# A change to a kernel

A Trainium2 kernel in raw Bass. Each change is traced through the code before it is run; then its result is given, and at the end why.

## The inputs

From the reference program:

~~~python
D_MODEL = 1024
BATCH = 1
SEQ = 512
DEPTH = 2
N_MIXERS = 2
N_RET_LAYERS = (DEPTH + 1) // 2
N_CONV_LAYERS = DEPTH // 2
RET_HEADS = 4
RET_DK = 256
RET_DV = 512
RET_QK = RET_HEADS * RET_DK
RET_V = RET_HEADS * RET_DV
RET_IN = 2 * RET_QK + 2 * RET_V
RET_CHUNK = 128
ROPE_BASE = 10000.0
CONV_WIDTH = 31
MOE_GROUPS = 4
MOE_EXPERTS_PER_GROUP = 8
MOE_EXPERTS = MOE_GROUPS * MOE_EXPERTS_PER_GROUP
MOE_TOPK = 2
MOE_FF = 512
MOE_BLOCK = 128
NORM_EPS = 1e-6
kernel_name = "hybrid_retention_conformer_hmoe"
_drawn_inputs = setup_inputs
def setup_inputs(seed: int = 0) -> dict:
    key = jax.random.key(seed)
    ks = iter(jax.random.split(key, 32))
    D = D_MODEL
    f32 = jnp.float32
    def nrm(shape, scale):
        return jax.random.normal(next(ks), shape, f32) * scale
    x = jax.random.normal(next(ks), (BATCH, SEQ, D), f32)
    offs = jax.random.randint(next(ks), (BATCH, 1), 0, 1024, dtype=jnp.int32)
    positions = (jnp.arange(SEQ, dtype=jnp.int32)[None, :] + offs).astype(jnp.int32)
    return {
        "x": x,
        "positions": positions,
        "norm_mix_g": 1.0 + nrm((DEPTH, D), 0.01),
        "norm_ffn_g": 1.0 + nrm((DEPTH, D), 0.01),
        "ret_w_in": nrm((N_RET_LAYERS, D, RET_IN), D ** -0.5),
        "ret_head_g": 1.0 + nrm((N_RET_LAYERS, RET_V), 0.01),
        "ret_w_out": nrm((N_RET_LAYERS, RET_V, D), RET_V ** -0.5),
        "conv_w_pw1": nrm((N_CONV_LAYERS, D, 2 * D), D ** -0.5),
        "conv_b_pw1": nrm((N_CONV_LAYERS, 2 * D), 0.01),
        "conv_w_dw": nrm((N_CONV_LAYERS, CONV_WIDTH, D), CONV_WIDTH ** -0.5),
        "conv_b_dw": nrm((N_CONV_LAYERS, D), 0.01),
        "conv_ln_g": 1.0 + nrm((N_CONV_LAYERS, D), 0.01),
        "conv_ln_b": nrm((N_CONV_LAYERS, D), 0.01),
        "conv_w_pw2": nrm((N_CONV_LAYERS, D, D), D ** -0.5),
        "conv_b_pw2": nrm((N_CONV_LAYERS, D), 0.01),
        "moe_w_rg": nrm((DEPTH, D, MOE_GROUPS), D ** -0.5),
        "moe_b_rg": nrm((DEPTH, MOE_GROUPS), 0.01),
        "moe_w_re": nrm((DEPTH, D, MOE_EXPERTS), D ** -0.5),
        "moe_b_re": nrm((DEPTH, MOE_EXPERTS), 0.01),
        "moe_w_gate": nrm((DEPTH, MOE_EXPERTS, D, MOE_FF), D ** -0.5),
        "moe_w_up": nrm((DEPTH, MOE_EXPERTS, D, MOE_FF), D ** -0.5),
        "moe_w_down": nrm((DEPTH, MOE_EXPERTS, MOE_FF, D), MOE_FF ** -0.5),
        "final_norm_g": 1.0 + nrm((D,), 0.01),
    }
def setup_inputs(seed=0):
    import zlib
    import numpy as np
    out = dict(_drawn_inputs(seed))
    spreads = {}
    factors = {'ret_head_g': 12.794,
     'conv_b_pw1': 3.908,
     'conv_b_dw': 3.539,
     'conv_ln_g': 33.315,
     'conv_ln_b': 32.31,
     'conv_b_pw2': 21.432,
     'moe_b_rg': 15.118,
     'final_norm_g': 32.057,
     'norm_ffn_g': 5.572,
     'moe_b_re': 4.593}
    for name, (base, spread) in spreads.items():
        noise = np.random.default_rng([zlib.crc32(name.encode()), seed]).standard_normal(out[name].shape)
        drawn = base * np.exp(spread * noise) if base else spread * noise
        out[name] = jnp.asarray(drawn.astype(out[name].dtype))
    for name, factor in factors.items():
        out[name] = (out[name] * factor).astype(out[name].dtype)
    return out
~~~

## The kernel

This version passes the check below. Parts that the changes do not touch are left out, as marked.

~~~python
from contextlib import ExitStack
import numpy as np
import concourse.bass as bass
from concourse import mybir
ALU = mybir.AluOpType
ACT = mybir.ActivationFunctionType
F32 = mybir.dt.float32
F32R = mybir.dt.float32r
I32 = mybir.dt.int32
U32 = mybir.dt.uint32
AX = mybir.AxisListType.X
P = 128
S = 512
D = 1024
NT = S // P
KT = D // P
HEADS, DK, DV = 4, 256, 512
QK, RV = HEADS * DK, HEADS * DV
WIDTH = 31
PAD = WIDTH - 1
NG, NPG = 4, 8
NE = NG * NPG
FF = 512
NL = 2
EPS = 1e-6
BLK = 32
QW = D // 4
GRP = 8
NBLK = 72
BIG = 1.0e6
FAR = 1.0e30
SLOT = 4096
NSLOT = 6
NWT = 4
TILES = 8
C_ID, C_TRI, C_ONE, C_IOTA, C_MOD = 0, 128, 256, 384, 456
C_INV, C_QOFF, C_REV4, C_REV32, C_A = 584, 585, 586, 590, 622
C_EYE, NCONST = 630, 662
G_MIX, G_FFN, G_HEAD, B_PW1, B_DW, LN_G, LN_B, W_DW = 0, 16, 32, 48, 64, 72, 80, 88
NPAR = W_DW + KT * WIDTH
DEPTH = 3
LOOPED = NE // DEPTH * DEPTH
ROUNDS = 2
HELD = (15, 13)
DIAGS = 16
TWO_PI = 6.283185307179586
PI = 3.1415925
ROUND = 12582912.0
TURN = (6.28125, 0.0019350051879882812, 3.0199159819567e-07)
class Link:
    def __init__(self, eng, sem):
        self.eng, self.sem, self.n = eng, sem, 0
    def sent(self, ins):
        ins.then_inc(self.sem, 1)
        self.n = self.n + 1
    def wait(self):
        self.eng.wait_ge(self.sem, self.n)
    def done(self, ins):
        self.sent(ins)
        self.wait()
def program(nc, x_in, pos_in, const_in, decay_in, par_in, w_qk, w_v, w_g, w_out, w_pw1, w_pw2, b_pw2,
            w_router, b_router, w_gu0, w_gu1, w_down, g_final, tok_in, out):
    with ExitStack() as ctx:
        def sb(name, shape, dt=F32):
            return ctx.enter_context(nc.sbuf_tensor(name, shape, dt))
        def sem(name):
            return ctx.enter_context(nc.semaphore(name))
        def sems(name, n):
            return [sem(f"{name}{i}") for i in range(n)]
        def next_tensor():
            return -(-nc.sbuf_base // 32) * 32
        ps = ctx.enter_context(nc.psum_tensor("ps", [P, 8, 512], F32))
# ... lines 73 to 76 left out
        hT = sb("hT", [P, KT, S])
# ... lines 78 to 82 left out
        area_c = sb("area_c", [P, 6144])
        trig_at = next_tensor()
        trig = sb("trig", [P, 2, S])
        const = sb("const", [P, NCONST])
        par = sb("par", [P, NPAR])
        wr = sb("wr", [P, NL, KT, NG + NE])
# ... lines 89 to 95 left out
        coef = sb("coef", [P, 3, 8])
        wts_hi = sb("wts_hi", [P, 8], F32R)
        wts = sb("wts", [P, 8])
        pos = sb("pos", [P, 2 * NT])
# ... lines 100 to 106 left out
        def over(name, shape, under, words):
            return nc.alloc_sbuf_tensor_at(name, shape, F32R, offset=under + 4 * words)
# ... lines 109 to 114 left out
        route_at = 4096
        onehot_r = over("onehot_r", [P, (NT * 2 + 1) * NE], area_c_at, route_at + 1152)
        slot_hot_r = over("slot_hot_r", [P, 8, P], trig_at, 0)
        block_hot_r = over("block_hot_r", [P, 3, 8, NBLK], area_c_at, route_at)
# ... lines 119 to 121 left out
        ident = const[:, C_ID:C_ID + P]
# ... lines 123 to 137 left out
        uT = area_b[:, :].rearrange("p (c s) -> p c s", c=KT)
        qT = area_c[:, 0:1024].rearrange("p (d s) -> p d s", d=2)
        kT = area_c[:, 1024:2048].rearrange("p (d s) -> p d s", d=2)
        tmp = area_c[:, 2048:4096].rearrange("p (d s) -> p d s", d=4)
        ang, turns, low, wrap = (tmp[:, n, :] for n in range(4))
        sin, cos = trig[:, 0, :], trig[:, 1, :]
        decay = area_c[:, 4096:6144].rearrange("p (h s) -> p h s", h=HEADS)
        z = area_c[:, 0:4096].rearrange("p (c s) -> p c s", c=KT)
        sig = area_c[:, 4096:5120].rearrange("p (b s) -> p b s", b=2)
        ln_root, ln_scale = sig[:, 0, :], sig[:, 1, :]
        z_sum = area_c[:, 5120:5632]
        held = [z[:, 4:8, :], ring[:, 2, 0:2048].rearrange("p (c s) -> p c s", c=4)]
        z_squares = area_a[:, :].rearrange("p (c s) -> p c s", c=KT)
        room = area_c[:, route_at:route_at + 2048]
        logitsT = area_c[0:NG + NE, route_at:route_at + S]
        logits = room[:, 512:656].rearrange("p (i e) -> p i e", i=NT)
        le = room[:, 656:784].rearrange("p (i e) -> p i e", i=NT)
        eq = room[:, 784:912].rearrange("p (i e) -> p i e", i=NT)
        block_hot = room[:, 1152:1728].rearrange("p (j b) -> p j b", j=8)
        work = room[:, 0:256].rearrange("p (j e) -> p j e", j=8)
        group_hot = room[:, 1768:1784].rearrange("p (i g) -> p i g", i=NT)
        pick, best, second, gate = (room[:, 1784 + 4 * n:1788 + 4 * n] for n in range(4))
        rank, base = room[:, 1800:1808], room[:, 1808:1816]
        ranki, blki = room[:, 1816:1824].bitcast(I32), room[:, 1824:1832].bitcast(I32)
        count, blocks, upto = room[:, 1832:1864].bitcast(I32), room[:, 1864:1896], room[:, 1896:1928]
        places = [ring[:, n, :] for n in range(NSLOT)] + \
            [area_c[:, 0:SLOT], area_b[:, 0:SLOT], hT[:, :, :].rearrange("p k s -> p (k s)")]
        gfin = bias_2[:, :]
        tok_number = trig[:, 0, :]
        slot_loaded = sems("slot_loaded", 3 * DEPTH)
        x_loaded = sems("x_loaded", NT)
        const_loaded = sem("const_loaded")
        decay_loaded = sem("decay_loaded")
        par_loaded = sem("par_loaded")
# ... lines 172 to 196 left out
        sig_ready, u_ready, z_ready, mean_mm, centred, squared, var_mm, lnroot_ready, zn_ready, \
            zh_ready, pw2_mm, x2_added, pad_zero, dve_conv = (
                sem(n) for n in ("sig_ready", "u_ready", "z_ready", "mean_mm", "centred", "squared", "var_mm",
                                 "lnroot_ready", "zn_ready", "zh_ready", "pw2_mm", "x2_added", "pad_zero",
                                 "dve_conv"))
        def both(name):
            return sems(name, NL)
        wts_ready, rstd_ready, logitT_ready, logitT_mm, logit_mm, exp_arg, exp_ready, onehot_ready, rank_mm, cum_ready, spread_ready, idx_mm, idx_ready = (
            both(n) for n in ("wts_ready", "rstd_ready", "logitT_ready", "logitT_mm", "logit_mm", "exp_arg", "exp_ready", "onehot_ready", "rank_mm", "cum_ready",
                              "spread_ready", "idx_mm", "idx_ready"))
        hot_step, rows_known, pick_mm, staged = (both(n) for n in ("hot_step", "rows_known", "pick_mm", "staged"))
        tok_loaded, slot_known, tok_hot, y_split, y_rounded, first_mm, second_mm, added = (
            both(n) for n in ("tok_loaded", "slot_known", "tok_hot", "y_split", "y_rounded", "first_mm", "second_mm", "added"))
        gu_half = both("gu_half")
        t1_mm, hgT_ready, gu_mm, silu_ready, act_ready, t2_mm, aT_ready, y_mm = (
            both(n) for n in ("t1_mm", "hgT_ready", "gu_mm", "silu_ready", "act_ready", "t2_mm", "aT_ready", "y_mm"))
        after_ret = [64, 64, 64, 64, 0, 0, 0, 0, 0]
        def expert_base(l, s):
            experts = len(range(s // 3, NE, DEPTH))
            return after_ret[s] + l * (16 * experts + in_conv[s])
        slots_of = [(0, 1, 2), (3, 4, 5), (6, 7, 8)]
        in_conv = [32, 32, 16, 16, 0, 0, 0, 0, 0]
        ret_tiles = HEADS * 4 * TILES
        pw1_tiles = 4 * TILES
        def diagonal(c, n):
            return diag[:, c, n, :] if n < DIAGS else diag_more[:, (n - DIAGS) * KT + c, :]
        def tile_column(output, k):
            return (k % 4) * D + (k // 4) * 512 if output else k * 512
# ... lines 225 to 227 left out
        def _(sp):
            def load_slot(s, w):
                sp.dma_start(places[s], w).then_inc(slot_loaded[s], 16)
            qk_all, v_all, g_all, o_all = (w.rearrange("h p c -> (h p) c") for w in (w_qk, w_v, w_g, w_out))
            sp.dma_start(const[:, :], const_in).then_inc(const_loaded, 16)
            for i in range(NT):
                sp.dma_start(x[:, i, :], x_in[i * P:(i + 1) * P, :]).then_inc(x_loaded[i], 16)
            load_slot(0, w_qk[0])
            sp.dma_start(area_b[:, 0:S].bitcast(I32), pos_in.partition_broadcast(P)).then_inc(pos_loaded, 16)
            load_slot(1, w_v[0])
            sp.dma_start(decay[:, :, :], decay_in.rearrange("h p s -> p h s")).then_inc(decay_loaded, 16)
            load_slot(2, w_g[0])
            sp.dma_start(wr[:, :, :, :], w_router).then_inc(router_loaded, 16)
            sp.dma_start(bias_2[:, :], b_pw2.partition_broadcast(P)).then_inc(router_loaded, 16)
            sp.dma_start(bias_r[:, :, :].rearrange("p l e -> p (l e)"), b_router.partition_broadcast(P)) \
# ... lines 243 to 253 left out
            def first_experts(l, tiles):
                sources = [(w_gu0, 0), (w_gu1, 0), (w_down, 0), (w_gu0, 1), (w_gu1, 1), (w_down, 1)]
                for s, (w, e) in enumerate(sources):
                    if s < 4:
                        sp.wait_ge(lo_ready, tiles[s])
                    elif s == 4:
                        sp.wait_ge(tile_used, NWT + tiles[4])
                    load_slot(s, w[l, e])
            first_experts(0, [ret_tiles - n * TILES for n in (3, 2, 1, 0, 0)])
            for l in range(NL):
# ... lines 264 to 272 left out
                sp.wait_ge(idx_mm[l], 1)
                sp.dma_start(tok_number, tok_in.partition_broadcast(P)).then_inc(tok_loaded[l], 16)
                if l == 1:
                    sp.dma_start(gfin, g_final.partition_broadcast(P)).then_inc(gfin_loaded, 16)
# ... lines 277 to 329 left out
        def _(pool):
            def split_lo(n, place, s, at):
                pool.wait_ge(hi_ready, n + 1)
                nc.gpsimd.tensor_tensor(w_lo[:, place, :], ring[:, s, at:at + 512],
                                        w_hi[:, place, :].bitcast(F32), ALU.subtract).then_inc(lo_ready, 1)
# ... lines 335 to 338 left out
            for l in range(NL):
                if l == 1:
                    for n in range(pw1_tiles + 2 * TILES):
                        if n == pw1_tiles + NWT:
                            pool.wait_ge(z_ready, 2)
                            nc.gpsimd.tensor_tensor(z_sum, z[:, 0, :], z[:, 1, :], ALU.add).then_inc(z_summed, 1)
                            for c in (2, 3):
                                pool.wait_ge(z_ready, c + 1)
                                pool.wait_ge(z_summed, c - 1)
                                nc.gpsimd.tensor_tensor(z_sum, z_sum, z[:, c, :], ALU.add).then_inc(z_summed, 1)
                        split_lo(ret_tiles + n, n % NWT, n // TILES % 4, tile_column(False, n % TILES))
                pool.wait_ge(idx_ready[l], 1)
                pool.wait_ge(tok_loaded[l], 16)
                total = pool.value_load(cum[0:1, NE:NE + 1], min_val=NE, max_val=NBLK - 1)
                with pool.Fori(0, total) as t:
                    pool.wait_ge(tok_hot[l], t + 1)
                    pool.nop(nofuse=True)
                    pool.tensor_copy(slot_now[:, :], slots[:, bass.ds(t, 1)]).then_inc(slot_known[l], 1)
                    pool.wait_ge(slot_known[l], t + 1)
                    pool.wait_ge(second_mm[l], t + 1)
                    pool.nop(nofuse=True)
                    nc.gpsimd.tensor_scalar(slot_tok[:, :], tok_number, slot_now[:, 0:1], None,
                                            ALU.is_equal).then_inc(tok_hot[l], 1)
        @block.scalar
        def _(act):
            link = Link(act, act_link)
            def norm_roots(n, x_ready):
                for i in range(NT):
                    x_ready(i)
                    link.done(nc.scalar.activation(xn[:, i, :], x[:, i, :], ACT.Square, accum_out=ss[:, i:i + 1]))
                    nc.scalar.activation(rt[:, i:i + 1], ss[:, i:i + 1], ACT.Sqrt, bias=eps,
                                         scale=1.0 / D).then_inc(root_ready, 1)
            def split_hi(n, place, s, at):
                act.wait_ge(tile_used, n + 1)
                nc.scalar.copy(w_hi[:, place, :], ring[:, s, at:at + 512]).then_inc(hi_ready, 1)
            def norm_hi(n, m, gain, tiles=range(KT)):
                for k in tiles:
                    act.wait_ge(hT_mm, KT * n + k + 1)
                    nc.scalar.activation(hT_hi[:, k, :], ps[:, k, :], ACT.Copy,
                                         scale=par[:, gain + k:gain + k + 1]).then_inc(hThi_ready, 1)
            def turned_x(n):
                for k in range(0, KT, 2):
                    act.wait_ge(hT_mm, KT * n + k + 1)
                    nc.scalar.copy(hT[:, k, :], ps[:, k, :]).then_inc(hT_even, 1)
            def expert_norm(l):
                act.wait_ge(rstd_ready[l], 1)
                for i in range(NT):
                    nc.scalar.activation(xn[:, i, :], x[:, i, :], ACT.Copy, scale=rstd[:, i:i + 1]) \
                        .then_inc(xn_ready, 1)
            def expert_blocks(l):
                act.wait_ge(exp_arg[l], 1)
                nc.scalar.activation(group_exp, group_exp, ACT.Exp).then_inc(exp_ready[l], 1)
                act.wait_ge(exp_arg[l], 2)
                nc.scalar.activation(expert_exp, expert_exp, ACT.Exp).then_inc(exp_ready[l], 1)
                act.wait_ge(cum_ready[l], 1)
                total = act.value_load(cum[0:1, NE:NE + 1], min_val=NE, max_val=NBLK - 1)
                act.wait_ge(idx_ready[l], 1)
                with act.Fori(0, total) as t:
                    act.wait_ge(gu_mm[l], t + 1)
                    nc.scalar.activation(sg_e[:, :], ps[:, 2, 0:P], ACT.Silu).then_inc(silu_ready[l], 1)
                    act.wait_ge(t2_mm[l], t + 1)
                    nc.scalar.copy(aT_e[:, :], ps[:, 3, 0:P]).then_inc(aT_ready[l], 1)
                    act.wait_ge(y_mm[l], t + 1)
                    act.wait_ge(second_mm[l], t + 1)
                    nc.scalar.activation(y_hi[:, :], ps[:, 3, P:P + QW], ACT.Copy,
                                         scale=slots[:, bass.ds(t + NBLK, 1)]).then_inc(y_rounded[l], 1)
            act.dma_start(par[:, :], par_in).then_inc(par_loaded, 16)
            act.wait_ge(par_loaded, 16)
            norm_hi(0, 0, G_MIX, range(0, KT // 2))
            for h in range(HEADS):
                A, B = banks_of[h % 2]
                def split(s, first, last):
                    for k in range(first, last):
                        split_hi(4 * TILES * h + (s * TILES + k), k % NWT, s, tile_column(s == 3, k))
# ... lines 413 to 417 left out
                if h == 0:
# ... lines 419 to 423 left out
                    link.wait()
                    nc.scalar.activation(x_rt, x_ss, ACT.Sqrt, bias=eps, scale=1.0 / D).then_inc(x_root_ready, 1)
                split(0, NWT, TILES)
                if h == 0:
# ... lines 428 to 446 left out
                for i in range(NT):
# ... lines 448 to 451 left out
                    nc.scalar.activation(rt[:, i:i + 1], ss[:, i:i + 1], ACT.Sqrt, bias=x_eps[:, i:i + 1],
                                         scale=1.0 / DV).then_inc(oroot_ready, 1)
                for f in range(NT):
                    act.wait_ge(tr_mm, 4 * h + (f + 1))
                    nc.scalar.activation(oT_hi[:, f, :], ps[:, A + f, :], ACT.Copy,
                                         scale=par[:, 4 * h + G_HEAD + f:4 * h + G_HEAD + f + 1]).then_inc(oT_ready, 1)
                split(3, NWT, TILES)
            turned_x(1)
# ... lines 460 to 462 left out
            def split_conv(first, last):
                for n in range(first, last):
                    if n % TILES == 0:
                        s = n // TILES % 4
                        act.wait_ge(slot_loaded[s], expert_base(1, s) - in_conv[s] + (16 if n < pw1_tiles else 32))
                    split_hi(ret_tiles + n, n % NWT, n // TILES % 4, tile_column(False, n % TILES))
# ... lines 469 to 491 left out
            act.wait_ge(var_mm, 1)
            nc.scalar.activation(ln_root, ps[:, 3, :], ACT.Sqrt, bias=eps, scale=1.0 / D).then_inc(lnroot_ready, 1)
            for k in range(KT):
                act.wait_ge(zn_ready, k + 1)
                nc.scalar.activation(z[:, k, :], z[:, k, :], ACT.Silu, bias=par[:, LN_B + k:LN_B + k + 1],
                                     scale=par[:, LN_G + k:LN_G + k + 1]).then_inc(zh_ready, 1)
                act.wait_ge(zh_ready, k + 1)
                nc.scalar.copy(hT_hi[:, k, :], z[:, k, :]).then_inc(hThi_ready, 1)
# ... lines 500 to 507 left out
        def _(pe):
            def turn_norm(n):
                for i in range(NT):
                    pe.wait_ge(xn_ready, 4 * (n - 1) + i + 1)
                    for k in range(KT):
                        last = nc.tensor.transpose(ps[:, k, i * P:(i + 1) * P], xn[:, i, k * P:(k + 1) * P], ident)
                        if i == NT - 1:
                            last.then_inc(hT_mm, 1)
            def turn_x(added, count):
                for k in range(KT):
                    for i in range(NT):
                        if k == 0:
                            pe.wait_ge(added, count - NT)
                        elif k == KT // 2:
                            pe.wait_ge(added, count - NT + i + 1)
                        last = nc.tensor.transpose(ps[:, k, i * P:(i + 1) * P], x[:, i, k * P:(k + 1) * P], ident)
                    last.then_inc(hT_mm, 1)
            def stay_awake(bank, times):
                for _ in range(times):
                    nc.tensor.matmul(ps[:, bank, :], ident, const[:, 0:512], start=True, stop=True)
            def three(at, lhs, rhs, start, stop):
                nc.tensor.matmul(at, lhs[0], rhs[0], start=start, stop=False)
                nc.tensor.matmul(at, lhs[0], rhs[1], start=False, stop=False)
                return nc.tensor.matmul(at, lhs[1], rhs[0], start=False, stop=stop)
            def product(number, bank, weights_stand, operand=None, begin=True, last=True, tiles=range(TILES),
                        split=None, turned=None, done=None):
                tokens = operand or (hT_hi, hT_lo)
# ... lines 535 to 555 left out
            def pick_rows(l, t):
                pe.wait_ge(rows_known[l], t + 1)
                if not (isinstance(t, int) and t == 0):
                    pe.wait_ge(staged[l], t)
                for i in range(NT):
                    for g in range(4):
                        last = nc.tensor.matmul(ps[32 * g:32 * g + 32, 0, 0:QW], block_rows[:, i, :],
                                                xn[:, i, g * QW:(g + 1) * QW],
                                                start=(i == 0), stop=(i == NT - 1), tile_position=(0, 32 * g))
                last.then_inc(pick_mm[l], 1)
            def turn_block(l, t):
                pe.wait_ge(staged[l], t + 1)
                for c in range(2):
                    last = nc.tensor.transpose(ps[:, 1, c * P:(c + 1) * P], hg[:, c * P:(c + 1) * P], ident)
                last.then_inc(t1_mm[l], 1)
            def route(l):
                for k in range(KT):
                    pe.wait_ge(hT_odd if k % 2 else hT_even, 4 * l + k // 2 + 1)
                    last = nc.tensor.matmul(ps[0:NG + NE, 0, :], wr[:, l, k, :], hT[:, k, :],
                                            start=(k == 0), stop=(k == KT - 1))
                last.then_inc(logitT_mm[l], 1)
                pe.wait_ge(logitT_ready[l], 1)
                for i in range(NT):
                    last = nc.tensor.transpose(ps[:, 1, i * 64:i * 64 + NG + NE], logitsT[:, i * P:(i + 1) * P],
                                               ident[0:NG + NE, 0:NG + NE])
                last.then_inc(logit_mm[l], 1)
                stay_awake(4, 6)
                pe.wait_ge(onehot_ready[l], 1)
                nc.tensor.matmul(ps[:, 5, 0:9 * NE], counting[:, 0, :], onehot_r[:, :], start=True, stop=False)
                for j in range(8):
                    last = nc.tensor.matmul(
                        ps[:, 5, (j + 1) * NE:9 * NE].rearrange("p (r e) -> p r e", e=NE), counting[:, 1, :],
                        onehot_r[:, j * NE:(j + 1) * NE].unsqueeze(1).to_broadcast([P, 8 - j, NE]),
                        start=False, stop=(j == 7))
                last.then_inc(rank_mm[l], 1)
                stay_awake(4, 4)
                for i in range(NT):
                    pe.wait_ge(xn_ready, 4 * (2 * l) + i + 1)
                pick_rows(l, 0)
                turn_block(l, 0)
                pe.wait_ge(spread_ready[l], 1)
                for j in range(8):
                    last = nc.tensor.matmul(ps[:, 7, 0:3 * NBLK].rearrange("p (q b) -> p q b", q=3), slot_hot_r[:, j, :],
                                            block_hot_r[:, :, j, :], start=(j == 0), stop=(j == 7))
                last.then_inc(idx_mm[l], 1)
            def put_rows(half, bank, done):
                for i in range(2):
                    cols = slice((2 * half + i) * P, (2 * half + i + 1) * P)
                    for n, part in enumerate((y_hi, y_lo)):
                        for g in range(4):
                            rows = slice(32 * g, 32 * g + 32)
                            last = nc.tensor.matmul(ps[:, bank + g, i * QW:(i + 1) * QW], slot_tok[rows, cols],
                                                    part[rows, :], start=(i == 0 and n == 0), stop=(i == 1 and n == 1),
                                                    tile_position=(32 * g, 0))
                last.then_inc(done, 1)
            def one_block(l, t, turn, s_gu0, s_gu1, s_down):
# ... lines 612 to 614 left out
                for n, (s, done) in enumerate(((s_gu0, gu_half), (s_gu1, gu_mm))):
# ... lines 616 to 623 left out
                    if n == 0:
                        pe.wait_ge(y_split[l], t + 1)
                        pe.wait_ge(tok_hot[l], t + 1)
                        pe.wait_ge(added[l], 4 * t + 4)
                        put_rows(0, 4, first_mm[l])
                pick_rows(l, t + 1)
                pe.wait_ge(act_ready[l], t + 1)
                nc.tensor.transpose(ps[:, 3, 0:P], a_e[:, :], ident).then_inc(t2_mm[l], 1)
                pe.wait_ge(added[l], 4 * t + 6)
                put_rows(1, 4, second_mm[l])
                turn_block(l, t + 1)
# ... lines 635 to 642 left out
            def experts(l):
# ... lines 644 to 658 left out
                total = pe.value_load(cum[0:1, NE:NE + 1], min_val=NE, max_val=NBLK - 1)
                pe.wait_ge(y_split[l], total + 1)
                pe.wait_ge(tok_hot[l], total + 1)
                pe.wait_ge(added[l], 4 * total + 4)
                put_rows(0, 0, first_mm[l])
                put_rows(1, 4, second_mm[l])
# ... lines 665 to 678 left out
                    def tile(s):
                        return lambda k: 4 * TILES * h + (s * TILES + k)
# ... lines 681 to 727 left out
            def square(r, c):
                return slice(32 * r, 32 * r + 32), slice(32 * c, 32 * c + 32)
# ... lines 730 to 767 left out
        def _(dve):
            link = Link(dve, dve_link)
            V = nc.vector
            def scale_norm(n, tiles=range(NT)):
                for i in tiles:
                    dve.wait_ge(root_ready, 4 * (n - 1) + i + 1)
                    link.done(V.reciprocal(rstd[:, i:i + 1], rt[:, i:i + 1]))
                    if n < 4:
                        V.tensor_scalar(xn[:, i, :], x[:, i, :], rstd[:, i:i + 1], None, ALU.mult) \
                            .then_inc(xn_ready, 1)
                    else:
                        V.scalar_tensor_tensor(out=xn[:, i, :], in0=x[:, i, :], scalar=rstd[:, i:i + 1],
                                               in1=gfin[:, :], op0=ALU.mult, op1=ALU.mult).then_inc(xn_ready, 1)
            def turned_x(n):
                for k in range(1, KT, 2):
                    dve.wait_ge(hT_mm, KT * n + k + 1)
                    V.tensor_copy(hT[:, k, :], ps[:, k, :]).then_inc(hT_odd, 1)
            def expert_norm(l, n):
                dve.wait_ge(root_ready, 4 * (n - 1) + NT)
                V.reciprocal(rstd[:, :], rt[:, :]).then_inc(rstd_ready[l], 1)
            def norm_lo(n, m, gain):
                for k in range(KT):
                    dve.wait_ge(hThi_ready, KT * m + k + 1)
                    V.scalar_tensor_tensor(out=hT_lo[:, k, :], in0=ps[:, k, :], scalar=par[:, gain + k:gain + k + 1],
                                           in1=hT_hi[:, k, :].bitcast(F32), op0=ALU.mult, op1=ALU.subtract) \
                        .then_inc(hTlo_ready, 1)
            def first_max(l, scores, best, rev, n, oh, ready=None):
                shape = [P, NT, n]
                link.done(V.tensor_tensor(eq[:, :, 0:n], scores, best.unsqueeze(2).to_broadcast(shape), ALU.is_equal))
                link.done(V.tensor_tensor(eq[:, :, 0:n], eq[:, :, 0:n], rev.unsqueeze(1).to_broadcast(shape), ALU.mult))
                link.done(V.tensor_reduce(pick[:, :], eq[:, :, 0:n], AX, ALU.max))
                ins = V.tensor_tensor(oh, eq[:, :, 0:n], pick[:, :].unsqueeze(2).to_broadcast(shape), ALU.is_equal)
                if ready is None:
                    link.done(ins)
                else:
                    ins.then_inc(ready, 1)
            def know_rows(l, t):
                first = isinstance(t, int) and t == 0
                if not first:
                    dve.wait_ge(rows_known[l], t)
                    dve.wait_ge(pick_mm[l], t)
                dve.wait_ge(hot_step[l], 2 * t + 1)
                V.tensor_tensor(both_hot[:, :, :], const[:, C_MOD:C_MOD + BLK].unsqueeze(1).to_broadcast([P, 8, BLK]),
                                pos[:, :].unsqueeze(2).to_broadcast([P, 8, BLK]), ALU.is_equal) \
                    .then_inc(hot_step[l], 1)
                dve.wait_ge(hot_step[l], 2 * t + 2)
                V.tensor_tensor(block_rows[:, :, :], both_hot[:, 0:NT, :], both_hot[:, NT:2 * NT, :], ALU.add) \
                    .then_inc(rows_known[l], 1)
                V.tensor_scalar(pos[:, :], pos[:, :], -float(BLK), None, ALU.add).then_inc(hot_step[l], 1)
            def turned_block(l, t, gain):
                dve.wait_ge(t1_mm[l], t + 1)
                for c in range(2):
                    ins = V.tensor_tensor(
                        hgT[:, :, :].rearrange("p (q c) s -> p c q s", c=2)[:, c],
                        ps[:, 1, c * P:(c + 1) * P].rearrange("p (q s) -> p q s", q=4),
                        par[:, gain:gain + KT].rearrange("p (q c) -> p c q", c=2)[:, c].unsqueeze(2)
                        .to_broadcast([P, 4, BLK]), ALU.mult)
                ins.then_inc(hgT_ready[l], 1)
            def stage(l, t):
                if not (isinstance(t, int) and t == 0):
                    dve.wait_ge(t1_mm[l], t)
                dve.wait_ge(pick_mm[l], t + 1)
                V.tensor_copy(hg[:, :], ps[:, 0, 0:QW]).then_inc(staged[l], 1)
            def route(l, gain):
                dve.wait_ge(logitT_mm[l], 1)
                V.tensor_copy(logitsT, ps[0:NG + NE, 0, :]).then_inc(logitT_ready[l], 1)
                dve.wait_ge(logit_mm[l], 1)
                dve.wait_ge(rstd_ready[l], 1)
                for i in range(NT):
                    link.sent(V.scalar_tensor_tensor(out=logits[:, i, :], in0=ps[:, 1, i * 64:i * 64 + NG + NE],
                                                     scalar=rstd[:, i:i + 1], in1=bias_r[:, l, :],
                                                     op0=ALU.mult, op1=ALU.add))
                link.wait()
                lg = logits[:, :, 0:NG]
                link.done(V.tensor_reduce(best[:, :], lg, AX, ALU.max))
                V.tensor_tensor(group_exp.rearrange("p (i g) -> p i g", i=NT), lg,
                                best[:, :].unsqueeze(2).to_broadcast([P, NT, NG]), ALU.subtract) \
                    .then_inc(exp_arg[l], 1)
                first_max(l, lg, best[:, :], const[:, C_REV4:C_REV4 + NG], NG, group_hot[:, :, :])
                link.done(V.tensor_scalar(group_hot[:, :, :], group_hot[:, :, :], -1.0, FAR, ALU.add, ALU.mult))
                for i in range(NT):
# ... lines 849 to 879 left out
                link.done(V.tensor_tensor_scan(upto[:, :], blocks[:, :], blocks[:, :], 0.0, ALU.add, ALU.bypass))
                link.sent(V.tensor_copy(cum[:, 1:NE + 1], upto[:, :]))
                link.done(V.tensor_scalar(count[:, 0:1], upto[:, NE - 1:NE], -1.0, None, ALU.add))
                V.tensor_single_scalar(cum[:, NE + 1:NE + 2], count[:, 0:1], 3, ALU.arith_shift_right) \
                    .then_inc(cum_ready[l], 1)
                link.done(V.tensor_tensor(upto[:, :], upto[:, :], blocks[:, :], ALU.subtract))
                rank3 = ps[:, 5, 0:8 * NE].rearrange("p (j e) -> p j e", j=8)
                link.done(V.tensor_tensor(work[:, :, :], rank3, oh, ALU.mult))
                link.done(V.tensor_reduce(rank[:, :], work[:, :, :], AX, ALU.add))
                link.done(V.tensor_tensor(work[:, :, :], oh, upto[:, :].unsqueeze(1).to_broadcast([P, 8, NE]), ALU.mult))
                link.done(V.tensor_reduce(base[:, :], work[:, :, :], AX, ALU.add))
                V.scalar_tensor_tensor(out=pos[:, :], in0=base[:, :], scalar=float(BLK), in1=rank[:, :],
                                       op0=ALU.mult, op1=ALU.add).then_inc(hot_step[l], 1)
                know_rows(l, 0)
                link.done(V.tensor_copy(ranki[:, :], rank[:, :]))
                link.done(V.tensor_single_scalar(blki[:, :], ranki[:, :], 5, ALU.arith_shift_right))
                link.done(V.tensor_single_scalar(ranki[:, :], ranki[:, :], BLK - 1, ALU.bitwise_and))
                link.done(V.tensor_copy(rank[:, :], ranki[:, :]))
                link.done(V.tensor_tensor(base[:, :], base[:, :], blki[:, :], ALU.add))
                link.done(V.tensor_tensor(block_hot[:, :, :],
                                          const[:, C_IOTA:C_IOTA + NBLK].unsqueeze(1).to_broadcast([P, 8, NBLK]),
                                          base[:, :].unsqueeze(2).to_broadcast([P, 8, NBLK]), ALU.is_equal))
                link.sent(V.tensor_tensor(slot_hot_r[:, :, :],
                                          const[:, C_MOD:C_MOD + P].unsqueeze(1).to_broadcast([P, 8, P]),
                                          rank[:, :].unsqueeze(2).to_broadcast([P, 8, P]), ALU.is_equal))
                stage(l, 0)
                link.sent(V.tensor_tensor(block_hot_r[:, 0], block_hot[:, :, :],
                                          coef[:, 0, :].unsqueeze(2).to_broadcast([P, 8, NBLK]), ALU.mult))
                turned_block(l, 0, gain)
                link.done(V.tensor_tensor(block_hot_r[:, 1], block_hot[:, :, :],
                                          coef[:, 1, :].unsqueeze(2).to_broadcast([P, 8, NBLK]), ALU.mult))
                V.tensor_tensor(block_hot_r[:, 2], block_hot[:, :, :],
                                coef[:, 2, :].unsqueeze(2).to_broadcast([P, 8, NBLK]), ALU.mult) \
                    .then_inc(spread_ready[l], 1)
                know_rows(l, 1)
                dve.wait_ge(idx_mm[l], 1)
                link.done(V.tensor_copy(slots[:, NBLK:2 * NBLK], ps[:, 7, 2 * NBLK:3 * NBLK]))
                link.sent(V.tensor_tensor(slots[:, NBLK:2 * NBLK], slots[:, NBLK:2 * NBLK], ps[:, 7, NBLK:2 * NBLK],
                                          ALU.add))
                link.done(V.tensor_copy(slots[:, 0:NBLK], ps[:, 7, 0:NBLK]))
                V.sem_inc(idx_ready[l], 1)
                link.sent(V.tensor_scalar(y_hi[:, :], const[:, 0:QW], 0.0, None, ALU.mult))
                link.sent(V.tensor_scalar(y_lo[:, :], const[:, 0:QW], 0.0, None, ALU.mult))
                link.done(V.tensor_scalar(slot_tok[:, :], const[:, 0:S], 0.0, None, ALU.mult))
                V.sem_inc(y_split[l], 1)
                V.sem_inc(tok_hot[l], 1)
                V.sem_inc(added[l], 4)
            def add_tile(i, bank):
                return V.tensor_tensor(x[:, i, :].rearrange("p (g c) -> p g c", g=4),
                                       x[:, i, :].rearrange("p (g c) -> p g c", g=4),
                                       ps[:, bank:bank + 4, i % 2 * QW:(i % 2 + 1) * QW], ALU.add)
            def expert_blocks(l, gain, n):
                total = dve.value_load(cum[0:1, NE:NE + 1], min_val=NE, max_val=NBLK - 1)
                with dve.Fori(0, total) as t:
                    dve.wait_ge(first_mm[l], t + 1)
                    add_tile(0, 4).then_inc(added[l], 1)
                    add_tile(1, 4).then_inc(added[l], 1)
                    dve.wait_ge(silu_ready[l], t + 1)
                    V.tensor_tensor(a_e[:, :], sg_e[:, :], ps[:, 2, P:2 * P], ALU.mult).then_inc(act_ready[l], 1)
                    stage(l, t + 1)
                    dve.wait_ge(second_mm[l], t + 1)
                    add_tile(2, 4).then_inc(added[l], 1)
                    turned_block(l, t + 1, gain)
                    add_tile(3, 4).then_inc(added[l], 1)
                    dve.wait_ge(y_rounded[l], t + 1)
                    V.scalar_tensor_tensor(out=y_lo[:, :], in0=ps[:, 3, P:P + QW],
                                           scalar=slots[:, bass.ds(t + NBLK, 1)], in1=y_hi[:, :].bitcast(F32),
                                           op0=ALU.mult, op1=ALU.subtract).then_inc(y_split[l], 1)
                    know_rows(l, t + 2)
                if l == 1:
                    dve.wait_ge(gfin_loaded, 16)
                for i in range(NT):
                    if i % 2 == 0:
                        dve.wait_ge(second_mm[l] if i else first_mm[l], total + 1)
                    dve.wait_ge(added[l], 4 * total + (i + 1))
                    add_tile(i, 4 if i > 1 else 0).then_inc(combined, 1)
                    if i > 1:
# ... lines 957 to 1046 left out
            def glu(j):
                for c in (2 * j, 2 * j + 1):
                    dve.wait_ge(sig_ready, c + 1)
                    V.scalar_tensor_tensor(out=uT[:, c, PAD:PAD + S], in0=ps[:, 4 * (j % 2) + c % 2, :],
                                           scalar=par[:, B_PW1 + c:B_PW1 + c + 1], in1=sig[:, c % 2, :],
                                           op0=ALU.add, op1=ALU.mult).then_inc(u_ready, 1)
# ... lines 1053 to 1093 left out
            def scale_z(k):
                V.tensor_tensor(z[:, k, :], z[:, k, :], ln_scale, ALU.mult).then_inc(zn_ready, 1)
# ... lines 1096 to 1115 left out
_NAMES = ("x_in", "pos_in", "const_in", "decay_in", "par_in", "w_qk", "w_v", "w_g", "w_out", "w_pw1", "w_pw2", "b_pw2",
          "w_router", "b_router", "w_gu0", "w_gu1", "w_down", "g_final", "tok_in")
def shape_constants():
    c = np.zeros((P, NCONST), np.float32)
    p = np.arange(P)
    c[:, C_ID:C_ID + P] = np.eye(P)
    c[:, C_TRI:C_TRI + P] = p[:, None] < p[None, :]
    c[:, C_ONE:C_ONE + P] = 1.0
    c[:, C_IOTA:C_IOTA + NBLK] = np.arange(NBLK)
    c[:, C_MOD:C_MOD + P] = p % BLK
    c[:, C_INV] = np.float32(10000.0) ** (-np.arange(P, dtype=np.float32) / np.float32(P))
    c[:, C_QOFF] = p // BLK - 4
    c[:, C_EYE:C_EYE + BLK] = p[:, None] % BLK == np.arange(BLK)[None, :]
    c[:, C_REV4:C_REV4 + NG] = NG - np.arange(NG)
    c[:, C_REV32:C_REV32 + NE] = NE - np.arange(NE)
    for j in range(8):
        tok = (j % NT) * P + p
        c[:, C_A + j] = tok + 1
    gap = np.arange(S)[None, :] - p[:, None]
    decay = np.zeros((HEADS, P, S), np.float64)
    for h in range(HEADS):
        decay[h] = np.where(gap >= 0, (1.0 - 2.0 ** (-5.0 - h)) ** np.maximum(gap, 0), 0.0) * DK ** -0.5
    return c, decay.astype(np.float32)
def kernel(**inputs):
    import concourse.bacc as bacc
    from concourse.bass_utils import run_bass_kernel_spmd
    a = {k: np.asarray(v) for k, v in inputs.items()}
    const, decay = shape_constants()
    def columns(w):
        return w.reshape(-1, P).T
    def crossed(w):
        return w.reshape(2, 4, 4, BLK, -1).transpose(0, 2, 1, 3, 4).reshape(D, -1)
# ... lines 1148 to 1152 left out
    def slots(w):
        n = w.shape[1]
        return w.reshape(KT, P, n, 512).transpose(2, 1, 0, 3).reshape(n, P, SLOT)
    def tiled(w):
        rows, cols = w.shape[2:]
        return w.reshape(NL, NG, NPG, rows // P, P, cols).transpose(0, 2, 1, 4, 3, 5).reshape(NL, NE, P, SLOT)
# ... lines 1159 to 1175 left out
    aps = [nc.dram_tensor(n, arrays[n].shape, mybir.dt.from_np(arrays[n].dtype), kind="ExternalInput").ap()
           for n in _NAMES]
    out = nc.dram_tensor("out", (S, D), F32, kind="ExternalOutput").ap()
# ... lines 1179 to 1182 left out
~~~

## The check

Each version is built for the chip and then run in the instruction-level simulator with its race detector on. The run must end, and the outputs must be finite and agree with the reference within bounds. A version can fail by a data race, a semaphore race, a deadlock, NaN or inf, wrong values, a read of memory that it has not written, or a refusal by the build. The simulator fills memory that was never written with NaN and refuses most reads of bytes that still belong to an earlier tile.

## Change 1, to the kernel above

~~~diff
--- before.py
+++ after.py
@@ -35,7 +35,7 @@
 TILES = 8
 C_ID, C_TRI, C_ONE, C_IOTA, C_MOD = 0, 128, 256, 384, 456
 C_INV, C_QOFF, C_REV4, C_REV32, C_A = 584, 585, 586, 590, 622
-C_EYE, NCONST = 630, 662
+C_EYE, C_HALVES, NCONST = 630, 662, 698
 G_MIX, G_FFN, G_HEAD, B_PW1, B_DW, LN_G, LN_B, W_DW = 0, 16, 32, 48, 64, 72, 80, 88
 NPAR = W_DW + KT * WIDTH
 DEPTH = 3
@@ -149,7 +149,7 @@
         held = [z[:, 4:8, :], ring[:, 2, 0:2048].rearrange("p (c s) -> p c s", c=4)]
         z_squares = area_a[:, :].rearrange("p (c s) -> p c s", c=KT)
         room = area_c[:, route_at:route_at + 2048]
-        logitsT = area_c[0:NG + NE, route_at:route_at + S]
+        logitsT = area_c[0:64 + NG + NE, route_at:route_at + S]
         logits = room[:, 512:656].rearrange("p (i e) -> p i e", i=NT)
         le = room[:, 656:784].rearrange("p (i e) -> p i e", i=NT)
         eq = room[:, 784:912].rearrange("p (i e) -> p i e", i=NT)
@@ -159,6 +159,7 @@
         pick, best, second, gate = (room[:, 1784 + 4 * n:1788 + 4 * n] for n in range(4))
         rank, base = room[:, 1800:1808], room[:, 1808:1816]
         ranki, blki = room[:, 1816:1824].bitcast(I32), room[:, 1824:1832].bitcast(I32)
+        slot_of = room[:, 1728:1736].bitcast(I32)
         count, blocks, upto = room[:, 1832:1864].bitcast(I32), room[:, 1864:1896], room[:, 1896:1928]
         places = [ring[:, n, :] for n in range(NSLOT)] + \
             [area_c[:, 0:SLOT], area_b[:, 0:SLOT], hT[:, :, :].rearrange("p k s -> p (k s)")]
@@ -205,8 +206,8 @@
             both(n) for n in ("wts_ready", "rstd_ready", "logitT_ready", "logitT_mm", "logit_mm", "exp_arg", "exp_ready", "onehot_ready", "rank_mm", "cum_ready",
                               "spread_ready", "idx_mm", "idx_ready"))
         hot_step, rows_known, pick_mm, staged = (both(n) for n in ("hot_step", "rows_known", "pick_mm", "staged"))
-        tok_loaded, slot_known, tok_hot, y_split, y_rounded, first_mm, second_mm, added = (
-            both(n) for n in ("tok_loaded", "slot_known", "tok_hot", "y_split", "y_rounded", "first_mm", "second_mm", "added"))
+        blocks_hot, spread_act, rank_ready, slots_hot, tok_loaded, slot_known, tok_hot, y_split, y_rounded, first_mm, second_mm, added = (
+            both(n) for n in ("blocks_hot", "spread_act", "rank_ready", "slots_hot", "tok_loaded", "slot_known", "tok_hot", "y_split", "y_rounded", "first_mm", "second_mm", "added"))
         gu_half = both("gu_half")
         t1_mm, hgT_ready, gu_mm, silu_ready, act_ready, t2_mm, aT_ready, y_mm = (
             both(n) for n in ("t1_mm", "hgT_ready", "gu_mm", "silu_ready", "act_ready", "t2_mm", "aT_ready", "y_mm"))
@@ -347,6 +348,10 @@
                                 pool.wait_ge(z_summed, c - 1)
                                 nc.gpsimd.tensor_tensor(z_sum, z_sum, z[:, c, :], ALU.add).then_inc(z_summed, 1)
                         split_lo(ret_tiles + n, n % NWT, n // TILES % 4, tile_column(False, n % TILES))
+                pool.wait_ge(rank_ready[l], 1)
+                for j in range(8):
+                    nc.gpsimd.tensor_scalar(slot_hot_r[:, j, :], const[:, C_MOD:C_MOD + P], rank[:, j:j + 1], None,
+                                            ALU.is_equal).then_inc(slots_hot[l], 1)
                 pool.wait_ge(idx_ready[l], 1)
                 pool.wait_ge(tok_loaded[l], 16)
                 total = pool.value_load(cum[0:1, NE:NE + 1], min_val=NE, max_val=NBLK - 1)
@@ -390,6 +395,10 @@
                 nc.scalar.activation(group_exp, group_exp, ACT.Exp).then_inc(exp_ready[l], 1)
                 act.wait_ge(exp_arg[l], 2)
                 nc.scalar.activation(expert_exp, expert_exp, ACT.Exp).then_inc(exp_ready[l], 1)
+                act.wait_ge(blocks_hot[l], 1)
+                for j in range(8):
+                    nc.scalar.activation(block_hot_r[:, 1, j, :], block_hot[:, j, :], ACT.Copy,
+                                         scale=coef[:, 1, j:j + 1]).then_inc(spread_act[l], 1)
                 act.wait_ge(cum_ready[l], 1)
                 total = act.value_load(cum[0:1, NE:NE + 1], min_val=NE, max_val=NBLK - 1)
                 act.wait_ge(idx_ready[l], 1)
@@ -571,13 +580,14 @@
             def route(l):
                 for k in range(KT):
                     pe.wait_ge(hT_odd if k % 2 else hT_even, 4 * l + k // 2 + 1)
-                    last = nc.tensor.matmul(ps[0:NG + NE, 0, :], wr[:, l, k, :], hT[:, k, :],
-                                            start=(k == 0), stop=(k == KT - 1))
+                    at = 64 * (k % 2)
+                    last = nc.tensor.matmul(ps[at:at + NG + NE, 0, :], wr[:, l, k, :], hT[:, k, :],
+                                            start=(k < 2), stop=(k >= KT - 2), tile_position=(0, at))
                 last.then_inc(logitT_mm[l], 1)
                 pe.wait_ge(logitT_ready[l], 1)
                 for i in range(NT):
-                    last = nc.tensor.transpose(ps[:, 1, i * 64:i * 64 + NG + NE], logitsT[:, i * P:(i + 1) * P],
-                                               ident[0:NG + NE, 0:NG + NE])
+                    last = nc.tensor.matmul(ps[:, 1, i * 64:i * 64 + NG + NE], logitsT[:, i * P:(i + 1) * P],
+                                            const[0:64 + NG + NE, C_HALVES:C_HALVES + NG + NE], start=True, stop=True)
                 last.then_inc(logit_mm[l], 1)
                 stay_awake(4, 6)
                 pe.wait_ge(onehot_ready[l], 1)
@@ -594,6 +604,8 @@
                 pick_rows(l, 0)
                 turn_block(l, 0)
                 pe.wait_ge(spread_ready[l], 1)
+                pe.wait_ge(spread_act[l], 8)
+                pe.wait_ge(slots_hot[l], 8)
                 for j in range(8):
                     last = nc.tensor.matmul(ps[:, 7, 0:3 * NBLK].rearrange("p (q b) -> p q b", q=3), slot_hot_r[:, j, :],
                                             block_hot_r[:, :, j, :], start=(j == 0), stop=(j == 7))
@@ -830,7 +842,7 @@
                 V.tensor_copy(hg[:, :], ps[:, 0, 0:QW]).then_inc(staged[l], 1)
             def route(l, gain):
                 dve.wait_ge(logitT_mm[l], 1)
-                V.tensor_copy(logitsT, ps[0:NG + NE, 0, :]).then_inc(logitT_ready[l], 1)
+                V.tensor_copy(logitsT, ps[0:64 + NG + NE, 0, :]).then_inc(logitT_ready[l], 1)
                 dve.wait_ge(logit_mm[l], 1)
                 dve.wait_ge(rstd_ready[l], 1)
                 for i in range(NT):
@@ -890,27 +902,26 @@
                 link.done(V.tensor_reduce(base[:, :], work[:, :, :], AX, ALU.add))
                 V.scalar_tensor_tensor(out=pos[:, :], in0=base[:, :], scalar=float(BLK), in1=rank[:, :],
                                        op0=ALU.mult, op1=ALU.add).then_inc(hot_step[l], 1)
+                dve.wait_ge(hot_step[l], 1)
+                link.done(V.tensor_copy(ranki[:, :], pos[:, :]))
                 know_rows(l, 0)
-                link.done(V.tensor_copy(ranki[:, :], rank[:, :]))
+                link.sent(V.tensor_single_scalar(slot_of[:, :], ranki[:, :], BLK - 1, ALU.bitwise_and))
                 link.done(V.tensor_single_scalar(blki[:, :], ranki[:, :], 5, ALU.arith_shift_right))
-                link.done(V.tensor_single_scalar(ranki[:, :], ranki[:, :], BLK - 1, ALU.bitwise_and))
-                link.done(V.tensor_copy(rank[:, :], ranki[:, :]))
-                link.done(V.tensor_tensor(base[:, :], base[:, :], blki[:, :], ALU.add))
+                V.tensor_copy(rank[:, :], slot_of[:, :]).then_inc(rank_ready[l], 1)
+                link.done(V.tensor_copy(base[:, :], blki[:, :]))
                 link.done(V.tensor_tensor(block_hot[:, :, :],
                                           const[:, C_IOTA:C_IOTA + NBLK].unsqueeze(1).to_broadcast([P, 8, NBLK]),
                                           base[:, :].unsqueeze(2).to_broadcast([P, 8, NBLK]), ALU.is_equal))
-                link.sent(V.tensor_tensor(slot_hot_r[:, :, :],
-                                          const[:, C_MOD:C_MOD + P].unsqueeze(1).to_broadcast([P, 8, P]),
-                                          rank[:, :].unsqueeze(2).to_broadcast([P, 8, P]), ALU.is_equal))
-                stage(l, 0)
+                V.sem_inc(blocks_hot[l], 1)
                 link.sent(V.tensor_tensor(block_hot_r[:, 0], block_hot[:, :, :],
                                           coef[:, 0, :].unsqueeze(2).to_broadcast([P, 8, NBLK]), ALU.mult))
+                stage(l, 0)
                 turned_block(l, 0, gain)
-                link.done(V.tensor_tensor(block_hot_r[:, 1], block_hot[:, :, :],
-                                          coef[:, 1, :].unsqueeze(2).to_broadcast([P, 8, NBLK]), ALU.mult))
+                dve.wait_ge(spread_act[l], 8)
                 V.tensor_tensor(block_hot_r[:, 2], block_hot[:, :, :],
                                 coef[:, 2, :].unsqueeze(2).to_broadcast([P, 8, NBLK]), ALU.mult) \
                     .then_inc(spread_ready[l], 1)
+                dve.wait_ge(slots_hot[l], 8)
                 know_rows(l, 1)
                 dve.wait_ge(idx_mm[l], 1)
                 link.done(V.tensor_copy(slots[:, NBLK:2 * NBLK], ps[:, 7, 2 * NBLK:3 * NBLK]))
@@ -1125,6 +1136,7 @@
     c[:, C_MOD:C_MOD + P] = p % BLK
     c[:, C_INV] = np.float32(10000.0) ** (-np.arange(P, dtype=np.float32) / np.float32(P))
     c[:, C_QOFF] = p // BLK - 4
+    c[:, C_HALVES:C_HALVES + NG + NE] = p[:, None] % 64 == np.arange(NG + NE)[None, :]
     c[:, C_EYE:C_EYE + BLK] = p[:, None] % BLK == np.arange(BLK)[None, :]
     c[:, C_REV4:C_REV4 + NG] = NG - np.arange(NG)
     c[:, C_REV32:C_REV32 + NE] = NE - np.arange(NE)
~~~

### Trace

1. The hunks in order.
   - Constants: `C_HALVES` = 662 and `NCONST` = 698, adding 36 columns.
   - `logitsT` grows from 36 to 100 partitions, at `area_c` words 4096 to 4607.
   - `slot_of` is new: `room` words 1728 to 1735, int32.
   - Four semaphore pairs are new: `blocks_hot`, `spread_act`, `rank_ready`, `slots_hot`.
   - Pool makes `slot_hot_r` in eight instructions.
   - ACT makes `block_hot_r[:, 1]` in eight instructions.
   - PE `route`: the logits go into two column halves of bank 0, and four transposes become matmuls with `C_HALVES`. There are two new waits.
   - DVE `route`: a wider copy, block and slot taken from `pos`, `stage(l, 0)` moved, two products removed, and waits added.
   - `shape_constants` fills the new columns.

2. Constants. Columns 662 to 697 hold 36 = `NG + NE` values, the last exactly at `NCONST`. The growth is 144 bytes per partition. `c` is allocated with `NCONST`, and `const_in` loads the whole tensor. Row p has a one where `p % 64 == e`, so rows 0 to 35 and 64 to 99 carry ones. Rows 36 to 63 give 36 to 63, which matches no e, so they are zero.

3. Logit matmuls. k = 0 writes `ps[0:36, 0, :]` with start, and k = 1 writes `ps[64:100, 0, :]` with start. k = 2 to 5 accumulate alternately. k = 6 stops the first half, and k = 7 stops the second and increments `logitT_mm`. Does the second start clear the first group? The Trainium skill (PSUM page) makes the zero region the bank times the quadrants written. k = 0 touches quadrants 0 and 1, k = 1 touches 2 and 3. They are disjoint, so both sums survive. Column position 64 matches output partition 64, and 36 columns fit in the remaining 64.

4. Does `logitT_mm` on k = 7 cover k = 6 in the other column tile? The skill's TensorE page says matmuls start and complete in program order, so it does. Is bank 0 still being read when partitions 64 to 99 are first written? Its reader is `turned_x` for k = 0 on ACT. The k = 0 matmul waits for `hT_even` >= 4l + 1 and k = 1 follows in order on PE. Closed.

5. The copy reads `ps[0:100, 0, :]`, including rows 36 to 63, which no logit matmul writes. Are they unwritten or NaN? `turn_x` transposes into `ps[:, k, i * P:(i + 1) * P]`, all 128 partitions and 512 columns of bank 0, before `hT_even` can rise. A start clears bits, not data. The rows hold finite x values, and the zero rows of step 2 multiply them by zero. The stale rows contribute nothing.

6. The recombining matmul: stationary `logitsT[:, i*P:(i+1)*P]` is [100, 128], moving `const[0:100, ...]` is [100, 36], output is [128, 36] at columns 0, 64, 128, 192 of bank 1. Each one has start and stop, so clearing the bank's bits does not matter to finished outputs. Rows e and 64 + e are added, which is the even-k sum plus the odd-k sum: the full logit. All operands are F32.

7. The wider `logitsT` also covers partitions 36 to 99 of words 4096 to 4607. Earlier uses there include `decay` and `sig`, accessed on all partitions by the printed views. The old copy already needed those words in partitions 0 to 35. `work` overwrites `room[0:256]` only after `logit_mm`. No new overlap in time appears.

8. Block arithmetic. `pos` = 32 * base + rank. The new code waits `hot_step` >= 1 and copies `pos` to `ranki` with `link.done`. Only then does `know_rows(l, 0)` subtract 32 from `pos`. For base 5 and rank 40, `pos` is 200; 200 >> 5 = 6 = 5 + 1, and 200 & 31 = 8 = 40 & 31. These match the old results. `slot_of` is sent and `blki` is done, so the wait covers both before they are read. `know_rows(l, 0)` begins with a `hot_step` wait of 1, already met, and its counts stay 1, 2, 3.

9. `slot_of` at 1728 to 1735 lies after `block_hot` (1152 to 1727) and before `group_hot` (1768). No printed view names those words. Views in the omitted part cannot be checked.

10. Pool. `rank_ready` rises from the copy into `rank`. Pool reads `rank[:, j:j+1]` and `const`, and writes F32R one-hot columns into the `trig` words, all SBUF. Who else uses `trig`? In layer 0 it held sin and cos from the long finished retention phase. Before layer 1 it held `tok_number`, last read by Pool's own loop, whose last `tok_hot` PE waits for at `total + 1`, before layer 1's later work, and then the conv's `diag_more`, which PE reads before layer 1's `route`. The next `tok_number` DMA waits for `idx_mm`, and PE issues that only after `slots_hot` >= 8. Closed. Each j writes a distinct 128 columns, and the eight increments total 8 on that layer's own semaphore.

11. ACT. `block_hot_r` starts at `room` word 0, 576 words per q: q = 1 is words 576 to 1151, and q = 2 is words 1152 to 1727, the same bytes as `block_hot`. Does DVE overwrite `block_hot` while ACT reads it? DVE has `dve.wait_ge(spread_act[l], 8)` before q = 2. ACT starts after `blocks_hot`, raised after a `link.done` on `block_hot`. q = 1 covers `logits`, `le` and `eq`, whose printed DVE uses are already waited on. `coef` is written in the omitted lines; the old code read it on DVE with no later special wait, and `blocks_hot` follows a full `link` wait.

12. The removed `link.done` on q = 1 used to cover q = 0. Is q = 0 finished before q = 2 overwrites `block_hot`, and before PE reads it? The new order is q = 0, `stage(l, 0)`, `turned_block`. `stage` increments `staged`; PE waits for it in `turn_block` and increments `t1_mm`; DVE waits for `t1_mm`. The ScalarE/VectorE queues are strict FIFO, and the skill's VectorE page holds the next op until the pipe drains, with exceptions for unheld instructions. The passing kernel already publishes both hgT halves by an increment on the second one alone. q = 0 therefore precedes `staged`, and its completion reaches both consumers.

13. Cycles. DVE's `t1_mm` needs PE `pick_rows(l, 0)`, which needs `rows_known` 1 from `know_rows(l, 0)`, issued earlier, and `xn_ready`. ACT supplies `xn_ready` in `expert_norm`, whose call position is not printed; the old code also needed it before ACT could pass `idx_ready`. ACT's block wait depends on DVE steps after both exps, which ACT issues first, and through `rank_mm` on PE's rank matmuls, which PE issues before its new waits. `cum_ready` is earlier than `blocks_hot` on DVE. Pool waits only for `rank_ready`. PE's three waits all come from DVE, ACT and Pool steps that do not need `idx_mm`. DVE's `slots_hot` wait needs only Pool. No cycle.

14. The riskiest new access is the in-place q = 2 write over `block_hot` while ACT may read it; `dve.wait_ge(spread_act[l], 8)` closes it. Next is the read of rows 36 to 63 of bank 0, closed by `turn_x` and the zero rows of `C_HALVES`. What remains is the unseen use of words 1728 to 1735. The forecast is that the version passes.

Verdict before the run: it passes the check (chance of passing: 84 in 100).

### Result

The version passed the check. It also gave the right result on a Trainium2 chip.

## Why change 1 passed

A near version failed with a data race:

~~~text
PsumBankConflict: PSUM bank conflict (core 0): PE WRITE(ps) and the earlier PE WRITE(ps) both use PSUM bank 1, partitions 0-31, and nothing orders them: the earlier instruction is PE instruction #1747 and engine PE is only synchronized with PE instructions through #1746. PSUM collision: two Tensor Engine matmuls from different row tiles (stationary operands at SBUF partitions 0 and 64, tiling mode 64x128) write the same PSUM bank quadrant (partitions 0-127 and 0-127) without ordering. The PE array runs different row tiles of one tiling mode concurrently; on trn2 this is NRT error 1004 (PSUM_COLLISION) at 4 or more fp32 columns per matmul and silently wrong sums at 1-2 columns.
[cut]
~~~

From that version to this one (the hunks that bear on the fault; 3 others are left out):

~~~diff
--- before.py
+++ after.py
@@ -36,5 +36,5 @@
 C_ID, C_TRI, C_ONE, C_IOTA, C_MOD = 0, 128, 256, 384, 456
 C_INV, C_QOFF, C_REV4, C_REV32, C_A = 584, 585, 586, 590, 622
-C_EYE, NCONST = 630, 662
+C_EYE, C_HALVES, NCONST = 630, 662, 698
 G_MIX, G_FFN, G_HEAD, B_PW1, B_DW, LN_G, LN_B, W_DW = 0, 16, 32, 48, 64, 72, 80, 88
 NPAR = W_DW + KT * WIDTH
@@ -587,9 +587,6 @@
                 pe.wait_ge(logitT_ready[l], 1)
                 for i in range(NT):
-                    for at in (0, 64):
-                        rows = slice(at, at + NG + NE)
-                        last = nc.tensor.matmul(ps[:, 1, i * 64:i * 64 + NG + NE], logitsT[rows, i * P:(i + 1) * P],
-                                                ident[rows, rows], start=(at == 0), stop=(at == 64),
-                                                tile_position=(at, 0))
+                    last = nc.tensor.matmul(ps[:, 1, i * 64:i * 64 + NG + NE], logitsT[:, i * P:(i + 1) * P],
+                                            const[0:64 + NG + NE, C_HALVES:C_HALVES + NG + NE], start=True, stop=True)
                 last.then_inc(logit_mm[l], 1)
                 stay_awake(4, 6)
@@ -1139,4 +1137,5 @@
     c[:, C_INV] = np.float32(10000.0) ** (-np.arange(P, dtype=np.float32) / np.float32(P))
     c[:, C_QOFF] = p // BLK - 4
+    c[:, C_HALVES:C_HALVES + NG + NE] = p[:, None] % 64 == np.arange(NG + NE)[None, :]
     c[:, C_EYE:C_EYE + BLK] = p[:, None] % BLK == np.arange(BLK)[None, :]
     c[:, C_REV4:C_REV4 + NG] = NG - np.arange(NG)
~~~

The place that could most easily have broken is the recombining of the two logit halves in bank 1. The message names two PE writes to that bank from row tiles with stationary operands at SBUF partitions 0 and 64, in tiling mode 64x128, with nothing ordering them.

In the near version the only printed matmuls that fit are those on `logitsT[rows, ...]` for `at` = 0 and `at` = 64. They write the same 36 columns, with `tile_position=(at, 0)`, and the second adds to the first. Its output covers 128 partitions, so quadrants are shared.

The rule comes from the message and from the PSUM page of the Trainium skill, which agree: two TensorE writes from different row tiles of one tiling mode must not meet in one bank and quadrant. Program order on PE does not order them.

The passing version issues one matmul per token tile. Its stationary operand is `logitsT[:, i * P:(i + 1) * P]`, 100 partitions starting at 0, and its moving operand is `const[0:64 + NG + NE, C_HALVES:...]`. Rows e and 64 + e are summed inside the array, so no second row tile exists. The halves of bank 0 remain separate column tiles on disjoint quadrants, which the same page allows. The kernel before the change transposed from partition 0 only.

The trace in hindsight. The forecast was right. Step 6 decided it: one matmul over rows 0 to 99 gives the full logit. It never tested that matmul for row tiles, the risk shown by the near version; step 3 treated only the column halves.

Step 1 is false in "two products removed": one removed instruction is an `ALU.is_equal` comparison. Step 11 is false in "q = 1 covers `logits`": `logits` is words 512 to 655, so 64 of its 144 words lie in q = 0. Step 2 is off by one in "the last exactly at `NCONST`": the last column is 697 and `NCONST` is 698. Step 9 is false in "No printed view names those words": `decay` covers `area_c` words 4096 to 6143, which include `room` words 1728 to 1735.

Step 12 infers completion from FIFO and the drain, which the skill's VectorE page does not call a visibility fence. Steps 9, 11 and 13 leaned on left-out lines; the pass settles those doubts for the simulator.

To carry over. When a matmul is split by partition halves and the halves are added in PSUM, check whether the stationary operands start in different row tiles and write the same bank and quadrant. One matmul over the whole partition range with a stacked selector sums the halves without that pair.
